# A change to a kernel

A Trainium2 kernel in raw Bass. Each change is traced through the code before it is run; then its result is given, and at the end why.

## The inputs

From the reference program:

~~~python
D_MODEL = 1024
BATCH = 1
SEQ = 512
DEPTH = 1
PLE_DIM = 256
NSA_HEADS = 8
NSA_GROUPS = 2
NSA_HPG = NSA_HEADS // NSA_GROUPS
HEAD_DIM = 64
CMP_LEN = 32
CMP_STRIDE = 16
CMP_HIDDEN = 256
SEL_LEN = 64
SEL_TOP = 16
WINDOW = 512
Q_BLOCK = 128
FORCE_SCORE = 1e4
CONV_CH = 512
CONV_WIDTH = 31
D_FF = 2816
FFN_CONV_WIDTH = 3
EPS = 1e-6
NEG = -1e30
NSA_Q = NSA_HEADS * HEAD_DIM
NSA_KV = 3 * 2 * NSA_GROUPS * HEAD_DIM
NSA_GATE = 3 * NSA_HEADS
CONV_IN = 2 * CONV_CH
MERGE = 2 * D_MODEL
N_IN = NSA_Q + NSA_KV + NSA_GATE + CONV_IN + MERGE
IN_SPLITS = (NSA_Q, NSA_Q + NSA_KV, NSA_Q + NSA_KV + NSA_GATE, NSA_Q + NSA_KV + NSA_GATE + CONV_IN)
DEPTH_2 = 2
N_MIXERS = 2
N_HEADS = 16
HEAD_DIM_2 = D_MODEL // N_HEADS
CONV_WIDTH_2 = 3
D_FF_2 = 4 * D_MODEL
N_ATTN = (DEPTH_2 + 1) // 2
N_CONV = DEPTH_2 // 2
RMS_EPS = 1e-6
NEG_INF = -1e30
_drawn_inputs = setup_inputs
def setup_inputs(seed=0):
    out = dict(first_inputs(seed))
    for name, value in second_inputs(seed + 1).items():
        if name != "x":
            out[name + "_2"] = value
    return out
def setup_inputs(seed=0):
    import zlib
    import numpy as np
    out = dict(_drawn_inputs(seed))
    spreads = {}
    factors = {'cmp_pos_k': 64.0,
     'cmp_pos_v': 8.0,
     'conv_b': 2.876,
     'conv_ln_b': 5.488,
     'b_conv_out': 3.117,
     'ffn_conv_b': 2.696,
     'g_ple': 5.619}
    for name, (base, spread) in spreads.items():
        noise = np.random.default_rng([zlib.crc32(name.encode()), seed]).standard_normal(out[name].shape)
        drawn = base * np.exp(spread * noise) if base else spread * noise
        out[name] = __import__('jax').numpy.asarray(drawn.astype(out[name].dtype))
    for name, factor in factors.items():
        out[name] = (out[name] * factor).astype(out[name].dtype)
    return out
~~~

## The kernel

This version passes the check below. Parts that the changes do not touch are left out, as marked.

~~~python
import math
from contextlib import ExitStack
import numpy as np
import concourse.bass as bass
from concourse import mybir
P = 128
S = 512
D = 1024
DC = D // P
HD = 64
NEG = -1e30
EPS = 1e-6
# ... lines 13 to 16 left out
UW = 1024
# ... lines 18 to 24 left out
QB = S // P
# ... lines 26 to 35 left out
def layout_units():
# ... lines 37 to 55 left out
    stage("fox", 24)
# ... lines 57 to 89 left out
def bank_table():
    U = layout_units()
    bank = {}
# ... lines 93 to 95 left out
        bank[glu_unit(t)] = (4, 5, 6, 0, 1, 2, 3, 0)[t]
    for n in range(4):
        bank[kv_unit(n)] = (1, 2, 3, 0)[n]
    bank[U["q0"]], bank[U["gates"]] = 2, 0
    for u in range(U["pairs"], U["mix"]):
        bank[u] = u % 2
# ... lines 102 to 109 left out
    bank.update(zip(range(U["forget"], U["fox"] + 3), (2, 4, 5, 6)))
    for u in range(U["fox"] + 3, U["fox_out"]):
        bank[u] = u % 2
    bank[U["fox"] + 5] = NB
# ... lines 114 to 118 left out
    before, holder = {}, {}
    for u in sorted(bank):
        before[u] = holder.get(bank[u])
# ... lines 122 to 153 left out
def build(nc, x_in, p_in, weights, vectors, last_gain, out):
# ... lines 155 to 158 left out
    with ExitStack() as ctx:
        def sb(name, shape, dt=F32, scope=ctx):
            tile = scope.enter_context(nc.sbuf_tensor(name, shape, dt))
            rest = -(-(-math.prod(shape[1:]) // 8) * 8) % LINE
            if rest:
                scope.enter_context(nc.sbuf_tensor(name + "_rest", [P, rest], F32))
            return tile
        def sem(name):
            return ctx.enter_context(nc.semaphore(name))
# ... lines 168 to 174 left out
        with ExitStack() as sel:
            prob_s = sb("prob_s", [P, 2, 1280], scope=sel)
# ... lines 177 to 195 left out
        conv_acc = sb("conv_acc", [P, CT, S], scope=m1)
        with ExitStack() as early:
            sb("before_glu", [P, S], scope=early)
            glu = sb("glu", [P, CT, PAD + S], scope=early)
        o_hi = sb("o_hi", [P, 4, S], F32R, m1)
        sb("end_of_glu", [P, -(-(S + CT * (PAD + S) - 4 * S) // LINE) * LINE], scope=m1)
        o_lo = sb("o_lo", [P, 4, S], F32R, m1)
        with ExitStack() as early:
            cmask = sb("cmask", [P, QB, NCP], scope=early)
            own = sb("own", [2 * NC1, P], scope=early)
            causal = sb("causal", [P, P], scope=early)
            hid = sb("hid", [2 * NC1, 2, 2 * P], scope=early)
            hid_hi = sb("hid_hi", [P, 2, 2, 2 * NC1], F32R, early)
            hid_lo = sb("hid_lo", [P, 2, 2, 2 * NC1], F32R, early)
            kv_dup = sb("kv_dup", [P, 4, S], scope=early)
            blk = sb("blk", [P, 2, 16, 2 * NC1], scope=early)
            blk_hi = sb("blk_hi", [P, 2, 16, 2 * NC1], F32R, early)
        merge = sb("merge", [P, 16, S], scope=m1)
        with ExitStack() as att:
# ... lines 215 to 221 left out
            vc_lo = sb("vc_lo", [2 * NC1, P], F32R, att)
            gates = sb("gates", [P, QB, 32], scope=att)
            q_hi = sb("q_hi", [P, 2, S], F32R, att)
            q_lo = sb("q_lo", [P, 2, S], F32R, att)
            prob_c = sb("prob_c", [P, 2, QB, 2, NC1], scope=att)
            c_stat = sb("c_stat", [P, 4, 2, QB], scope=att)
            prob_w = sb("prob_w", [P, 2, 1280], scope=att)
            stat = sb("stat", [P, 3, 2, QB], scope=att)
            with ExitStack() as early:
                blk_lo = sb("blk_lo", [P, 2, 16, 2 * NC1], F32R, early)
            pt_hi = sb("pt_hi", [P, 2, S], F32R, att)
            pt_lo = sb("pt_lo", [P, 2, S], F32R, att)
            ln_sum = sb("ln_sum", [P, S], scope=att)
        y_hi = sb("y_hi", [P, DC, S], F32R, m1)
        y_lo = sb("y_lo", [P, DC, S], F32R, m1)
        m1.close()
        M = sb("mixed", [P, DC, S])
        with ExitStack() as ff:
            h_hi = sb("h_hi", [P, 2, 8, S], F32R, ff)
            h_lo = sb("h_lo", [P, 2, 8, S], F32R, ff)
            u4 = sb("u4", [P, 4, S], scope=ff)
            p_raw = sb("p_raw", [P, 2, S], scope=ff)
            p_hi = sb("p_hi", [P, 2, S], F32R, ff)
            p_lo = sb("p_lo", [P, 2, S], F32R, ff)
        with ExitStack() as pl:
            E = sb("ple_e", [P, DC, S], scope=pl)
            G = sb("last_gain", [P, D], scope=pl)
            fin = sb("fin", [P, 20], scope=pl)
        with ExitStack() as fx:
            fq_hi = sb("fq_hi", [P, 2, S], F32R, fx)
            fq_lo = sb("fq_lo", [P, 2, S], F32R, fx)
# ... lines 253 to 260 stand in the diff
            fpt_lo = sb("fpt_lo", [P, 2, S], F32R, fx)
            with ExitStack() as early:
                logf = sb("logf", [P, 4, S], scope=early)
            fo_hi = sb("fo_hi", [P, DC, S], F32R, fx)
            fo_lo = sb("fo_lo", [P, DC, S], F32R, fx)
# ... lines 266 to 271 stand in the diff
            c3t = sb("c3t", [P, 5, S], scope=c3)
        ps = ctx.enter_context(nc.psum_tensor("ps", [P, 8, S], F32))
        w_loaded = [sem(f"w_loaded{s}") for s in range(RAW)]
        w_hi_ready = sem("w_hi_ready")
        w_ready = sem("w_ready")
        unit_done = sem("unit_done")
        group_used = sem("group_used")
        bank_free = sem("bank_free")
        vec_loaded, p_loaded, out_stored = (sem(n) for n in ("vec_loaded", "p_loaded", "out_stored"))
        x_loaded = [sem(f"x_loaded{c}") for c in range(len(X_PARTS))]
        first_loaded, first_hi, first_ready = sem("first_loaded"), sem("first_hi"), sem("first_ready")
        gain_loaded = sem("gain_loaded")
        c_pool, c_dve, c_act = sem("const_pool"), sem("const_dve"), sem("const_act")
        squared, summed = sem("squared"), sem("summed")
        ssq_done, rms_done, inv_done, bcast_done, r_done = (
            sem(f"norm_{n}") for n in ("ssq", "rms", "inverse", "broadcast", "r"))
        prep_hi, prep_lo = sem("prep_hi"), sem("prep_lo")
        post_t, post_x = sem("post_t"), sem("post_x")
        final_x = sem("final_x")
        def stage_sems(stage, *names):
            return {n: sem(f"{stage}_{n}") for n in names}
        s_glu = stage_sems("glu", "t", "sig", "pad")
        s_cmp = stage_sems("cmp", "dup", "blk", "hi", "lo", "gelu", "turned", "ghi", "glo", "out", "khi", "klo")
        s_kv = stage_sems("kv", "hi", "lo", "turned", "zero")
        s_gate = stage_sems("gate", "sig", "turned", "ready")
        s_mrg = stage_sems("merge", "sig", "conv")
        s_ln = stage_sems("ln", "sum", "mean", "cent", "sq", "acc", "var", "sd", "inv", "bc", "n", "act", "hi", "lo")
        s_mix = stage_sems("mix", "a", "b", "hi", "lo")
# ... lines 300 to 306 stand in the diff
        s_ple = stage_sems("ple", "phi", "plo", "epe", "e", "t", "sig", "g")
        s_c3 = stage_sems("c3", "t", "zz", "z2", "tap", "y", "hi")
        s_fin = stage_sems("last", "z", "sq", "bias", "root", "inv", "turned", "g", "out")
        last_gain_loaded = sem("last_gain_loaded")
        def vcol(name, i, n=1):
            return vec[:, ds(i + VEC[name], n)]
        def norm2_col(layer, which, i):
            return vec[:, ds(i + (VEC["norm2"] + (layer * 6 + which) * DC), 1)]
        def in_two_parts(n):
            return n >= 4 and n % 2 == 0
        def copies(n):
            return n if n <= 3 else (n + 3) // 2
        TURN_BANKS = [BANK[U["ple2"] + 2 + i] for i in (1, 2, 3)] + [NB] + [BANK[U["ple2"] + 6 + i] for i in range(4)]
        block = ctx.enter_context(nc.Block())
        @block.sync
        def _(sp):
            def load(u):
                slot = u % RAW
                if u >= RAW:
                    sp.wait_ge(w_ready, u - RAW + 1)
                sp.dma_start(w_raw[:, slot:slot + 1, :].rearrange("p a n -> p (a n)"),
                             weights[ds(u, 1)].rearrange("a p n -> (a p) n")).then_inc(w_loaded[slot], 16)
            def load_x(c):
                a, b = X_PARTS[c]
                sp.dma_start(X[:, a:b, :], x_in[:, a:b, :]).then_inc(x_loaded[c], 16)
            load_x(0)
            sp.dma_start(w_raw[:, 0, UW // 2:UW], weights[0, :, UW // 2:UW]).then_inc(w_loaded[0], 16)
            load_x(1)
            load(1)
            load_x(2)
            load_x(3)
# ... lines 338 to 350 left out
        def _(pool):
# ... lines 352 to 366 left out
            for n, (first, base) in enumerate(((0, 0), (32, 0), (64, -1), (96, -1))):
                rows = head_sel[first:first + 32, :]
                pool.wait_ge(c_pool, 10 + n)
                pool.affine_select(out=rows, in_=rows, compare_op=ALU.not_equal, fill=1.0, base=base,
                                   pattern=[[-2, 8]], channel_multiplier=1).then_inc(c_pool, 1)
            for g in range(2):
                cols = own[:, g * HD:(g + 1) * HD]
                pool.affine_select(out=cols, in_=cols, compare_op=ALU.is_ge, fill=0.0, base=(NC1 - 1, -NC1)[g],
                                   pattern=[[0, HD]], channel_multiplier=(-1, 1)[g]).then_inc(c_pool, 1)
            pool.wait_ge(c_pool, 16)
            def low(u):
                slot = u % RING
                pool.wait_ge(w_hi_ready, u + 1)
                pool.tensor_tensor(w_lo[:, slot, :], w_raw[:, u % RAW, :], w_hi[:, slot, :].bitcast(F32),
                                   ALU.subtract).then_inc(w_ready, 1)
# ... lines 382 to 387 left out
            for half in range(2):
                cols = slice(half * UW // 2, (half + 1) * UW // 2)
                pool.wait_ge(first_hi if half == 0 else w_hi_ready, 1)
                pool.tensor_tensor(w_lo[:, 0, cols], w_raw[:, 0, cols], w_hi[:, 0, cols].bitcast(F32),
                                   ALU.subtract).then_inc(first_ready if half == 0 else w_ready, 1)
            u = 1
            for n, u0, embed in ((5, U["forget"], False), (7, U["mlp1_up0"], False), (9, U["ple1"] + 2, True),
                                 (11, U["conv3"], False), (13, U["mlp2_up0"], False), (15, U["ple2"] + 2, True)):
                while u < u0 + (2 if embed else 3):
                    low(u)
                    u += 1
                add_squares(n, 1, 3)
                if embed:
                    low(u)
                    u += 1
                add_squares(n, 3, 4)
                low(u)
                add_squares(n, 4, 6)
                low(u + 1)
                add_squares(n, 6, DC)
                u += 2
            while u < U["end"]:
                low(u)
# ... lines 411 to 416 left out
        def _(pe):
# ... lines 418 to 518 left out
            def hidden(kv, i):
                uu = hidden_unit(kv, i)
                if i == 0:
                    pe.wait_ge(s_cmp["lo"], kv + 1)
# ... lines 523 to 537 left out
            def values_turn(j):
                pe.wait_ge(bank_free, kv_unit(2 + j) + 1)
                if j:
                    pe.wait_ge(s_kv["lo"], 4)
# ... lines 542 to 564 left out
            for half in range(2):
                cols = slice(2 * P + half * P, 2 * P + (half + 1) * P)
                mm = three(ps[0:2 * NC1, 5, 0:P], hid_hi[:, 1, half, :], w_hi[:, uu % RING, cols], hid_lo[:, 1, half, :],
                           w_lo[:, uu % RING, cols], half == 0, half == 1)
# ... lines 569 to 575 left out
            def head_scores(A, s, qi, terms):
# ... lines 577 to 579 left out
                qs = slice(qi * P, n)
                for t, (a, b) in enumerate(terms):
                    for hd in range(2):
                        rows = slice(hd * HD, (hd + 1) * HD)
                        pe.matmul(ps[:, 2 + hd, 0:n], a[rows, qs], b[rows, 0:n], start=t == 0, stop=False)
# ... lines 585 to 587 left out
            def head_turn(A, y, kb, probs):
                if y:
                    pe.wait_ge(A["lo"], y)
                for hd in range(2):
                    for qi in range(kb, QB):
                        off = P_OFF[qi] + kb * P
                        mm = pe.transpose(ps[:, 4 + hd, qi * P:(qi + 1) * P], probs[:, hd, off:off + P], ident[:])
                mm.then_inc(A["turned"], 1)
            def head_values(A, y, kb, vh, vl, start, stop):
                pe.wait_ge(A["lo"], y + 1)
                for hd in range(2):
                    for t, (v, w) in enumerate(((vh, pt_hi), (vh, pt_lo), (vl, pt_hi))):
                        mm = pe.matmul(ps[:, 6, kb * P:S], v[:, hd, kb, :], w[:, hd, kb * P:S], start=start and t == 0 and hd == 0,
                                       stop=stop and t == 2 and hd == 1)
                mm.then_inc(A["pv"], 1)
# ... lines 603 to 608 left out
            def cmp_scores(p):
# ... lines 610 to 614 left out
                for qi in range(QB):
                    qs = slice(qi * P, (qi + 1) * P)
                    for t, (q, k) in enumerate(((q_hi, kc_hi), (q_hi, kc_lo), (q_lo, kc_hi))):
                        for hd in range(2):
                            rows = slice(hd * HD, (hd + 1) * HD)
                            mm = pe.matmul(ps[:, 2 + hd, qi * NCP:(qi + 1) * NCP], q[rows, p % 2, qs], k[rows, :],
                                           start=False, stop=t == 2 and qi == QB - 1)
                mm.then_inc(s_cs["scores"], 1)
            def cmp_turn(p):
                pe.wait_ge(A1["lo"], 9 * p + 4)
# ... lines 625 to 628 left out
            def cmp_values(p):
                pe.wait_ge(A1["lo"], 9 * p + 5)
                pe.matmul(ps[:, 6, :], vc_hi[:], pt_hi[0:2 * NC1, 0, :], start=False, stop=False)
                pe.matmul(ps[:, 6, :], vc_hi[:], pt_lo[0:2 * NC1, 0, :], start=False, stop=False)
                pe.matmul(ps[:, 6, :], vc_lo[:], pt_hi[0:2 * NC1, 0, :], start=False, stop=False).then_inc(A1["pv"], 1)
# ... lines 634 to 641 left out
            def turn(b, kb):
                if kb == 0:
                    pe.wait_ge(A1["probs"], 2 * QB * (b + 1))
                head_turn(A1, event(b) + kb, kb, (prob_s, prob_w)[b % 2])
            def values(b, kb):
                if b % 2 == 0 and kb == 0 and b:
                    pe.wait_ge(A1["olo"], b // 2)
                head_values(A1, event(b) + kb, kb, vv_hi[:, :, b % 2], vv_lo[:, :, b % 2], b % 2 == 0 and kb == 0, b % 2 == 1 and kb == QB - 1)
            pe.wait_ge(c_act, 5)
            pe.wait_ge(s_kv["lo"], 6)
# ... lines 652 to 712 left out
            pe.wait_ge(s_ln["lo"], 4)
# ... lines 714 to 718 left out
            def mixed_here(k):
                pe.wait_ge(s_mix["lo"], k + 1)
# ... lines 721 to 743 left out
            def embed_tiles(n, t0, t1):
                for t in range(t0, t1):
# ... lines 746 to 752 left out
                    for k in range(2):
# ... lines 754 to 756 left out
                        else:
                            wh, wl = (w[:, uu % RING, k * S:(k + 1) * S] for w in (w_hi, w_lo))
                            ph, pl_ = (x[:, k, m * P:(m + 1) * P] for x in (p_hi, p_lo))
                            mm = three(ps[:, BANK[u], :], ph, wh, pl_, wl, k == 0, k == 1)
# ... lines 761 to 774 left out
            def idle(u0, n):
                for _ in range(n):
                    pe.matmul(ps[:, BANK[u0], :], ident_r[:], ident_r[:].unsqueeze(1).to_broadcast([P, QB, P]), start=True, stop=True)
# ... lines 778 to 788 left out
            u0 = U["fox"]
# ... lines 790 to 795 left out
            def fox_here(k):
                pe.wait_ge(A2["olo"], CREDIT + 2 * k + 2)
            def fill_out(k):
                group(U["fox_out"], k, k + 1, fo_hi, fo_lo, fox_here)
            pe.wait_ge(r_done, copies(5))
            fill(ahead)
            def fox_pair(p):
                par = p % 2
                q, k = (fq_hi[:, par, :], fq_lo[:, par, :]), (fk_hi[:, par, :], fk_lo[:, par, :])
                def scores(qi):
                    e, n = 8 * p + 2 * qi, (qi + 1) * P
                    pe.wait_ge(A2["exps"], e + 2)
                    qs = slice(qi * P, n)
                    for t, (a, b) in enumerate(((q[0][:, qs], k[0]), (q[0][:, qs], k[1]), (q[1][:, qs], k[0]), (ones_r, c_head))):
                        for hd in range(2):
                            rows = slice(hd * HD, (hd + 1) * HD)
                            pe.matmul(ps[:, 2 + hd, 0:n], a[rows, :], b[rows, 0:n], start=t == 0, stop=False)
                    for hd in range(2):
                        pe.matmul(ps[:, 2 + hd, qs], ident_r[:], causal_r[:], start=False, stop=True).then_inc(A2["scores"], 1)
                def v_turn():
                    pe.wait_ge(bank_free, u0 + 3 * p + 3)
                    pe.wait_ge(A2["lo"], CREDIT + 8 * p)
                    for tb in range(QB):
                        mm = pe.transpose(ps[:, 4, tb * P:(tb + 1) * P], fv[:, 0, tb * P:(tb + 1) * P], ident[:])
                    mm.then_inc(A2["vturned"], 1)
                def turn(hd, kb):
                    e = 8 * p + 4 * hd + kb
                    pe.wait_ge(A2["lo"], e + 1)
                    if kb == 0:
                        pe.wait_ge(A2["probs"], CREDIT + 8 * p + 7 + hd)
                    for qi in range(kb, QB):
                        off = P_OFF[qi] + kb * P
                        mm = pe.transpose(ps[:, 4 + kb % 2, qi * P:(qi + 1) * P], fprob[:, hd, off:off + P], ident[:])
                    mm.then_inc(A2["turned"], 1)
                def pv(hd, kb):
# ... lines 831 to 839 stand in the diff
                    elif i < DC - 1:
                        fill_out(i)
                pe.wait_ge(bank_free, u0 + 3 * p + 2)
                pe.wait_ge(A2["crow"], p + 1)
                scores(0); more(0)
# ... lines 845 to 851 stand in the diff
                pe.wait_ge(A2["olo"], p * 2 + 2)
                if p == 0:
                    pe.wait_ge(bank_free, u0 + 6)
                pv(1, 0); turn(1, 2); more(8); pv(1, 1); turn(1, 3); more(9); pv(1, 2); more(10); pv(1, 3); more(11)
            for p in range(8):
                fox_pair(p)
            for _ in range(6):
                pe.matmul(ps[:, 2, :], ident_r[:], ident_r[:].unsqueeze(1).to_broadcast([P, QB, P]), start=True, stop=True)
            u0 = U["fox_out"]
            group(u0, DC - 1, DC, fo_hi, fo_lo, fox_here)
            for u in range(u0 + GROUPS[u0], U["mlp1_up0"]):
                unit(u, fo_hi, fo_lo)
            between(6, U["mlp1_up0"], (0, 2), 10)
            def mlp(n, norm_n, prep):
                for kind, p in ffn_order(len(FF2_PARTS)):
                    u0 = U[f"mlp{n}_{kind}{p}"]
                    if kind == "up" and p == 0:
                        group_and_norm(u0, norm_n, prep)
                        for u in range(u0 + GROUPS[u0], u0 + DC):
                            unit(u)
                    elif kind == "up":
                        for u in range(u0, u0 + DC):
                            unit(u)
                    else:
                        hidden0 = U[f"mlp{n}_up{p}"]
                        def hidden_here(k, hidden0=hidden0):
                            pe.wait_ge(bank_free, hidden0 + k + 1)
                        for u in range(u0, u0 + DC):
                            unit(u, h_hi[:, p % 2], h_lo[:, p % 2], DC, hidden_here if u == u0 else None)
            def embed_and_gate(n, norm_n, prep):
                pe.wait_ge(s_ple["plo"], n + 1)
# ... lines 883 to 947 left out
        def _(dve):
# ... lines 949 to 953 left out
            def low(out, x, hi, done):
                dve.tensor_tensor(out, x, hi.bitcast(F32), ALU.subtract).then_inc(done, 1)
# ... lines 956 to 975 left out
            for n, key in enumerate(("exps", "lo", "olo", "probs")):
                dve.memset(token[:, n + 1:n + 2], 0.0).then_inc(A2[key], CREDIT)
            dve.memset(token[:, 9:10], 0.0).then_inc(s_mrg["sig"], CREDIT)
            dve.wait_ge(c_dve, 1)
            for t in (vv_hi, vv_lo):
                for hd in range(2):
                    other = t[:, hd, :, :, (1 - hd) * HD:(2 - hd) * HD].rearrange("p a b c -> p (a b) c")
                    dve.tensor_scalar(other, ones[:, 0:HD].unsqueeze(1).to_broadcast([P, 2 * QB, HD]), 0.0, None,
# ... lines 984 to 1015 left out
            def blocks(kv, pos):
                for g in range(2):
                    src = kv_dup[:, 2 * kv + g, :].rearrange("p (c s) -> p s c", s=16)
                    for half in range(2):
                        o = blk[:, kv, 8 * half:8 * half + 8, g * NC1:(g + 1) * NC1]
                        at = VEC[pos] + 8 * half
                        dve.tensor_tensor(o, src[:, 0:16:2, half:half + NC1],
                                          vec[:, at:at + 8].unsqueeze(2).to_broadcast([P, 8, NC1]), ALU.add).then_inc(s_cmp["blk"], 1)
            def block_low(kv):
                dve.wait_ge(s_cmp["hi"], kv + 1)
                low(blk_lo[:, kv], blk[:, kv], blk_hi[:, kv], s_cmp["lo"])
            def hidden_low(kv):
                dve.wait_ge(s_cmp["ghi"], kv + 1)
                low(hid_lo[:, kv], ps[:, 6, kv * P:(kv + 1) * P].rearrange("p (a b) -> p a b", b=64)[:, :, 0:2 * NC1], hid_hi[:, kv],
# ... lines 1030 to 1033 left out
            def keys(j):
                kv_scaled(j, T[:, j:j + 1, :])
                dve.wait_ge(s_kv["hi"], j + 1)
                low(kk_lo[:, j, :], T[:, j, :], kk_hi[:, j, :], s_kv["lo"])
            def values_low(j):
                dve.wait_ge(s_kv["hi"], 4 + 2 * j)
                for hd in range(2):
                    cols = slice(hd * HD, (hd + 1) * HD)
                    low(vv_lo[:, hd, j, :, cols], ps[:, 3, :].rearrange("p (a b) -> p a b", b=P)[:, :, cols],
                        vv_hi[:, hd, j, :, cols], s_kv["lo"])
            dve.wait_ge(s_glu["pad"], 1)
            for j in range(4):
                uu = U["cmp_in"] + j
                dve.wait_ge(unit_done, uu + 1)
                dve.tensor_tensor(kv_dup[0:HD, j, :], ps[0:HD, BANK[uu], :], R[0:HD, 0, :], ALU.mult).then_inc(s_cmp["dup"], 1)
                dve.tensor_tensor(kv_dup[HD:P, j, 0:S - 1], ps[HD:P, BANK[uu], 1:S], R[HD:P, 0, 1:S], ALU.mult).then_inc(bank_free, 1)
# ... lines 1050 to 1080 left out
            def query_low(p):
                dve.wait_ge(A1["qhi"], p + 1)
                dve.scalar_tensor_tensor(q_lo[:, p % 2:p % 2 + 1, :], bank(query_unit(p)), HD ** -0.5,
# ... lines 1084 to 1093 left out
            for g in range(2):
                rows = slice(g * HD, (g + 1) * HD)
                low(kc_lo[rows, 0:NC1], ps[rows, 4, g * NC1:(g + 1) * NC1], kc_hi[rows, 0:NC1], s_cmp["klo"])
            dve.wait_ge(s_cmp["khi"], 3)
            dve.tensor_tensor(vc_lo[:], ps[0:2 * NC1, 5, 0:P], vc_hi[:].bitcast(F32), ALU.subtract).then_inc(s_cmp["klo"], 2)
            dve.wait_ge(s_kv["lo"], 2)
# ... lines 1100 to 1111 left out
            def split_turned(A, e, b, pt, kb):
                dve.wait_ge(A["hi"], e + 1)
                low(pt[1][:, b, kb * P:S], ps[:, 4 + b, kb * P:S], pt[0][:, b, kb * P:S], A["lo"])
# ... lines 1115 to 1125 left out
            def head_low(A, y, kb):
                dve.wait_ge(A["hi"], y + 1)
                low(pt_lo[:, :, kb * P:S], ps[:, 4:6, kb * P:S], pt_hi[:, :, kb * P:S], A["lo"])
# ... lines 1129 to 1143 left out
            def cmp_peak(p):
# ... lines 1145 to 1150 left out
                dve.tensor_tensor(prob_heads[p % 2], sc, c_stat[:, 0].unsqueeze(3).to_broadcast([P, 2, QB, NC1]),
                                  ALU.subtract).then_inc(s_cs["sub"], 1)
            def cmp_normalise(p):
# ... lines 1154 to 1164 left out
                dve.tensor_tensor(prob_heads[p % 2], prob_heads[p % 2], c_stat[:, 3].unsqueeze(3).to_broadcast([P, 2, QB, NC1]),
                                  ALU.mult).then_inc(s_cs["probs"], 1)
            def cmp_low(p):
                dve.wait_ge(A1["hi"], 9 * p + 5)
                low(pt_lo[0:2 * NC1, 0, :], ps[0:2 * NC1, 4, :], pt_hi[0:2 * NC1, 0, :], A1["lo"])
            def event(b):
                return 9 * (b // 2) + 5 * (b % 2)
            def out_low(p):
                dve.wait_ge(A1["ohi"], p + 1)
                low(o_lo[:, p, :], ps[:, 6, :], o_hi[:, p, :], A1["olo"])
# ... lines 1175 to 1188 left out
            for j in range(9):
                p, br, b = j // 2, j % 2, j - 1
                for i in range(QB):
# ... lines 1192 to 1207 left out
                    if b >= 0:
                        if i == 0 and b % 2:
                            cmp_low(b // 2)
                        elif i == 0 and b:
                            out_low(b // 2 - 1)
# ... lines 1213 to 1226 left out
            out_low(3)
# ... lines 1228 to 1232 left out
            for ct in range(CT):
# ... lines 1234 to 1236 left out
                if ct >= 1:
                    dve.wait_ge(s_ln["hi"], ct)
                    low(xg_lo[:, ct - 1, :], acc4[ct - 1], xg_hi[:, ct - 1, :], s_ln["lo"])
            dve.wait_ge(s_ln["hi"], CT)
            low(xg_lo[:, CT - 1, :], acc4[CT - 1], xg_hi[:, CT - 1, :], s_ln["lo"])
            def mix(m, sigmoids):
# ... lines 1243 to 1251 left out
                dve.wait_ge(s_mix["hi"], m + 1)
                low(y_lo[:, m:m + 1, :], T[:, j:j + 1, :], y_hi[:, m:m + 1, :], s_mix["lo"])
# ... lines 1254 to 1270 left out
            def p_low(n):
                dve.wait_ge(s_ple["phi"], n + 1)
                low(p_lo[:], p_raw[:], p_hi[:], s_ple["plo"])
# ... lines 1274 to 1346 left out
            u0 = U["fox"]
            def fox_scaled(n):
                if n % 3 < 2:
                    scaled(u0 + n, bank(u0 + n), A2["qk"])
                else:
                    scaled(u0 + n, fv[:])
            def fox_low(n):
                p, which, par = n // 3, n % 3, n // 3 % 2
                if which == 0:
                    dve.wait_ge(A2["qkhi"], 2 * p + 1)
                    dve.scalar_tensor_tensor(fq_lo[:, par:par + 1, :], bank(u0 + n), HD ** -0.5, fq_hi[:, par:par + 1, :].bitcast(F32),
                                             ALU.mult, ALU.subtract).then_inc(bank_free, 1)
                elif which == 1:
                    dve.wait_ge(A2["qkhi"], 2 * p + 2)
                    low(fk_lo[:, par:par + 1, :], bank(u0 + n), fk_hi[:, par:par + 1, :], bank_free)
# ... lines 1362 to 1373 left out
            dve.wait_ge(s_fg["act"], 3)
            dve.wait_ge(s_fg["dve"], 2)
            dve.tensor_tensor(f0, f2, f1, ALU.subtract).then_inc(s_fg["dve"], 1)
            dve.wait_ge(s_fg["dve"], 3)
            dve.tensor_tensor_scan(c_rows[:], f3, f0, 0.0, ALU.mult, ALU.add).then_inc(s_fg["dve"], 1)
            dve.wait_ge(s_fg["act"], 4)
            dve.wait_ge(s_fg["dve"], 4)
            for first in (32, 96):
                rows = slice(first, first + 32)
                low(c_rows[rows, :], c_rows[rows, :], c_hi[rows, :], s_fg["dve"])
            dve.wait_ge(s_fg["dve"], 6)
            dve.tensor_scalar(c_head[:], c_rows[:], head_sel[:, 0:1], None, ALU.mult).then_inc(A2["crow"], 1)
            counted = [3, 3]
            def fox_evict(p, i):
                if p == 7:
                    return
                while counted[1] < counted[0]:
                    fox_low(counted[1])
                    counted[1] += 1
                ended = 5 if (p, i) == (0, 0) else fox_made(p, i) // DC
                while counted[0] < ended:
                    fox_scaled(counted[0])
                    counted[0] += 1
            def fox_pair(p):
                e0 = 8 * p
                def mx(qi):
                    for hd in range(2):
                        peak(A2, e0 + 2 * qi + hd, hd, fstat, qi, 2 + hd)
                def nrm(qi):
                    for hd in range(2):
                        e = e0 + 2 * qi + hd
# ... lines 1405 to 1410 stand in the diff
                    low(fo_lo[rows, p:p + 1, :], ps[rows, 6 + hd:7 + hd, :], fo_hi[rows, p:p + 1, :], A2["olo"])
                def evict(i):
                    fox_evict(p, i)
# ... lines 1414 to 1430 stand in the diff
                counted[0] += 1
            while counted[1] < counted[0]:
                fox_low(counted[1])
                counted[1] += 1
            for p in range(8):
                fox_pair(p)
            def branch_out(u0, n):
                for m in range(DC):
                    dve.wait_ge(unit_done, u0 + m + 1)
                    dve.wait_ge(squared, DC * (n - 1) + m + 1)
                    if m:
                        add_square(n, m)
                    copy_to(M, m, u0 + m)
            def post(k, n, layer, which, after, prep=None):
                norm_inverse(n)
                dve.wait_ge(bcast_done, n)
                def branch(m):
                    dve.scalar_tensor_tensor(after[m % 2], M[:, m:m + 1, :], norm2_col(layer, which, m), ps[:, NB:NB + 1, :],
                                             ALU.mult, ALU.mult).then_inc(post_t, 1)
                def add(m):
                    dve.wait_ge(post_t, DC * k + m + 1)
                    dve.tensor_tensor(X[:, m:m + 1, :], X[:, m:m + 1, :], after[m % 2], ALU.add).then_inc(post_x, 1)
                for m in range(DC):
                    branch(m)
                    if prep is not None and m > 1:
                        prep_low(prep[0], m - 2, norm2_col(prep[1], prep[2], m - 2))
                    add(m)
                if prep is not None:
                    for m in (DC - 2, DC - 1):
                        prep_low(prep[0], m, norm2_col(prep[1], prep[2], m))
                    norm_inverse(n + 1)
# ... lines 1462 to 1466 left out
            def mlp(k):
                for kind, p in ffn_order(len(FF2_PARTS)):
                    u0 = U[f"mlp{k + 1}_{kind}{p}"]
                    if kind == "up":
                        for m in range(DC):
# ... lines 1472 to 1475 left out
                            dve.wait_ge(s_mlp["hi"], n + 1)
                            low(h_lo[:, p % 2, m:m + 1, :], t, h_hi[:, p % 2, m:m + 1, :], bank_free)
# ... lines 1478 to 1494 left out
            for m in range(DC):
# ... lines 1496 to 1510 left out
                dve.wait_ge(s_c3["hi"], m + 1)
# ... lines 1512 to 1546 left out
        def _(act):
            def copy_hi(out, x, done, scale=1.0):
                act.activation(out, x, ACT.Copy, scale=scale).then_inc(done, 1)
            split = [0]
            def highs(n):
                for u in range(split[0], min(n, U["end"])):
# ... lines 1553 to 1556 left out
                    act.activation(w_hi[:, u % RING, :], w_raw[:, u % RAW, :], ACT.Copy).then_inc(w_hi_ready, 1)
# ... lines 1558 to 1573 left out
            def prep_high(m, g):
                act.activation(xg_hi[:, m:m + 1, :], X[:, m:m + 1, :], ACT.Copy, scale=g).then_inc(prep_hi, 1)
# ... lines 1576 to 1578 left out
            def norm_copy(n):
                act.wait_ge(bcast_done, n)
                act.activation(R[:, 0, :], ps[:, NB, :], ACT.Copy).then_inc(r_done, 1)
# ... lines 1582 to 1584 left out
            act.activation(token[:, 13:14], eps_col[:], ACT.Copy).then_inc(c_act, 1)
            act.wait_ge(gain_loaded, 16)
            for m in range(DC):
                act.wait_ge(x_loaded[[a <= m < b for a, b in X_PARTS].index(True)], 16)
                prep_high(m, vcol("g_mix", m))
                if m == 0:
                    for half in range(2):
                        cols = slice(half * UW // 2, (half + 1) * UW // 2)
                        act.wait_ge(first_loaded if half == 0 else w_loaded[0], 16)
                        act.activation(w_hi[:, 0, cols], w_raw[:, 0, cols], ACT.Copy).then_inc(first_hi if half == 0 else w_hi_ready, 1)
# ... lines 1595 to 1601 left out
            act.activation(ident_r[:], ident[:], ACT.Copy).then_inc(c_act, 1)
            act.activation(causal_r[:], causal[:], ACT.Copy).then_inc(c_act, 1)
            act.activation(cmp_mask_r[:], cmask[:], ACT.Copy).then_inc(c_act, 1)
            act.activation(ones_r[:], ones[:], ACT.Copy).then_inc(c_act, 1)
# ... lines 1606 to 1613 left out
            def block_high(kv):
                act.wait_ge(s_cmp["blk"], 4 * (kv + 1))
                copy_hi(blk_hi[:, kv], blk[:, kv], s_cmp["hi"])
# ... lines 1617 to 1619 left out
            def hidden_high(kv):
                act.wait_ge(s_cmp["turned"], kv + 1)
                copy_hi(hid_hi[:, kv], ps[:, 6, kv * P:(kv + 1) * P].rearrange("p (a b) -> p a b", b=64)[:, :, 0:2 * NC1], s_cmp["ghi"])
            def keys(j):
                taken(kv_unit(j))
                copy_hi(kk_hi[:, j, :], T[:, j, :], s_kv["hi"])
            def values_high(j):
                act.wait_ge(s_kv["turned"], j + 1)
                for hd in range(2):
                    cols = slice(hd * HD, (hd + 1) * HD)
                    copy_hi(vv_hi[:, hd, j, :, cols], ps[:, 3, :].rearrange("p (a b) -> p a b", b=P)[:, :, cols], s_kv["hi"])
# ... lines 1631 to 1655 left out
            def query_high(p):
# ... lines 1657 to 1659 left out
                copy_hi(q_hi[:, p % 2:p % 2 + 1, :], bank(u), A1["qhi"], HD ** -0.5)
# ... lines 1661 to 1664 left out
            for g in range(2):
                rows = slice(g * HD, (g + 1) * HD)
                copy_hi(kc_hi[rows, 0:NC1], ps[rows, 4, g * NC1:(g + 1) * NC1], s_cmp["khi"])
            act.wait_ge(s_cmp["out"], 3)
            copy_hi(vc_hi[:], ps[0:2 * NC1, 5, 0:P], s_cmp["khi"])
# ... lines 1670 to 1676 left out
            def turned_hi(A, e, b, pt, kb):
                act.wait_ge(A["turned"], e + 1)
                copy_hi(pt[:, b, kb * P:S], ps[:, 4 + b, kb * P:S], A["hi"])
# ... lines 1680 to 1684 left out
            def head_high(A, y, kb):
                act.wait_ge(A["turned"], y + 1)
                copy_hi(pt_hi[:, :, kb * P:S], ps[:, 4:6, kb * P:S], A["hi"])
# ... lines 1688 to 1699 left out
            def cmp_high(p):
                act.wait_ge(A1["turned"], 9 * p + 5)
                copy_hi(pt_hi[0:2 * NC1, 0, :], ps[0:2 * NC1, 4, :], A1["hi"])
            def event(b):
                return 9 * (b // 2) + 5 * (b % 2)
            def out_high(p):
                act.wait_ge(A1["pv"], 9 * (p + 1))
                copy_hi(o_hi[:, p, :], ps[:, 6, :], A1["ohi"])
# ... lines 1708 to 1740 left out
            for ct in range(CT):
# ... lines 1742 to 1744 left out
                copy_hi(xg_hi[:, ct, :], conv_acc[:, ct, :], s_ln["hi"])
# ... lines 1746 to 1748 left out
            def mix(m):
                taken(U["mix"] + m)
                copy_hi(y_hi[:, m:m + 1, :], T[:, m % 2:m % 2 + 1, :], s_mix["hi"])
# ... lines 1752 to 1761 left out
            def p_high(n):
                act.wait_ge(p_loaded, 16 * (n + 1))
                copy_hi(p_hi[:], p_raw[:], s_ple["phi"])
# ... lines 1765 to 1772 left out
            for kind, p in ffn_order(len(FF1_PARTS)):
                u0 = U[f"ffn_{kind}{p}"]
                base = sum(FF1_PARTS[:p])
                if kind == "up":
                    for m in range(FF1_PARTS[p]):
# ... lines 1778 to 1792 left out
                        copy_hi(h_hi[:, p % 2, m:m + 1, :], gate, s_ffn["hhi"])
# ... lines 1794 to 1803 left out
            def embed_tiles(n, t0, t1):
                for t in range(t0, t1):
# ... lines 1806 to 1809 left out
                    act.activation(E[:, t:t + 1, :], bank(U[f"ple{n}"] + 2 + t % 4), ACT.Copy).then_inc(s_ple["e"], 1)
# ... lines 1811 to 1854 left out
            highs(U["forget"] + 1 + RING)
            u0 = U["fox"]
            def fox_high(n):
                p, which, par = n // 3, n % 3, n // 3 % 2
                highs(u0 + n + 1 + RING)
                if which < 2:
                    act.wait_ge(A2["qk"], 2 * p + which + 1)
                    copy_hi((fq_hi, fk_hi)[which][:, par:par + 1, :], bank(u0 + n), A2["qkhi"], (HD ** -0.5, 1.0)[which])
            taken(U["forget"])
            f0, f1, f2, f3 = (logf[:, n, :] for n in range(4))
            act.activation(f2, f0, ACT.Abs, bias=vec[:, VEC["b_forget"]:VEC["b_forget"] + 1]).then_inc(s_fg["act"], 1)
            act.wait_ge(s_fg["act"], 1)
            act.activation(f2, f2, ACT.Exp, scale=-1.0).then_inc(s_fg["act"], 1)
            fox_high(0)
            fox_high(1)
            act.wait_ge(s_fg["act"], 2)
            act.activation(f2, f2, ACT.Ln, bias=ones[:, 0:1]).then_inc(s_fg["act"], 1)
            fox_high(2)
            act.wait_ge(s_fg["dve"], 4)
            act.activation(c_hi[:], c_rows[:], ACT.Copy).then_inc(s_fg["act"], 1)
            split_up_to = [3]
            def fox_evict(p, i):
                if p == 7:
                    return
                while split_up_to[0] < fox_made(p, i) // DC:
                    fox_high(split_up_to[0])
                    split_up_to[0] += 1
            def fox_pair(p):
                e0 = p * 8
                def ex(qi):
                    for hd in range(2):
# ... lines 1886 to 1906 stand in the diff
            for p in range(8):
                fox_pair(p)
            def post(k, n, u0, layer, which, embed=None):
                def made(m):
                    act.wait_ge(post_x, DC * k + m + 1)
                    if embed is not None and m < 4:
                        embed_tiles(embed, *((3, 5), (5, 7), (7, 8), (8, 8))[m])
                        highs(u0 + (1, 2, 2, 3)[m])
                if embed is not None:
                    embed_tiles(embed, 0, 2)
                norm_root(n)
                if embed is not None:
                    embed_tiles(embed, 2, 3)
                before_group(n + 1, u0, lambda m: norm2_col(layer, which, m), made)
            def branch_out(u0, n):
                for m in range(DC):
                    act.wait_ge(unit_done, u0 + m + 1)
                    square_in_bank(n, bank(u0 + m), m)
                    highs(u0 + m + 1 + RING)
            def mlp(k):
                for kind, p in ffn_order(len(FF2_PARTS)):
                    u0 = U[f"mlp{k + 1}_{kind}{p}"]
                    if kind == "up":
                        for m in range(DC):
                            n = 32 * k + 8 * p + m
                            highs(u0 + (lead(m) if p == 0 else m + 1 + RING))
                            act.wait_ge(s_mlp["t"], n + 1)
                            act.activation(T2[:, m % 2:m % 2 + 1, :], bank(u0 + m), ACT.Relu).then_inc(s_mlp["r"], 1)
                            act.wait_ge(s_mlp["s"], n + 1)
                            copy_hi(h_hi[:, p % 2, m:m + 1, :], bank(u0 + m), s_mlp["hi"])
                    elif p < len(FF2_PARTS) - 1:
# ... lines 1938 to 1953 left out
            for m in range(DC):
                highs(u0 + ((8, 9)[m] if m < 2 else 3 * m + 3 + RING))
                act.wait_ge(s_c3["zz"], m + 1)
                act.activation(c3t[:, 4:5, :], bank(u0 + 3 * m + 1), ACT.Copy, scale=vcol("conv3_w", m + 2 * DC)).then_inc(s_c3["z2"], 1)
                act.wait_ge(s_c3["y"], m + 1)
                copy_hi(cy_hi[:, m:m + 1, :], bank(u0 + 3 * m), s_c3["hi"])
# ... lines 1960 to 1996 left out
def _pack(w, rows=None, cols=None):
    w = w if cols is None else w[:, cols]
# ... lines 1999 to 2002 left out
def _weights(a):
# ... lines 2004 to 2016 left out
    dup = [w_in[:, kv0 + i * P + g * HD:kv0 + i * P + (g + 1) * HD] for i in range(2) for g in range(2)]
# ... lines 2018 to 2022 left out
    heads = np.concatenate([np.arange(g * 256 + p * HD, g * 256 + (p + 1) * HD) for p in range(4) for g in range(2)])
# ... lines 2024 to 2026 left out
    add("cmp_out", np.concatenate([_pack(np.concatenate([k2, k2], 1)), np.tile(v2.reshape(2, P, 1, HD), (1, 1, 2, 1)).transpose(1, 0, 2, 3).reshape(1, P, 2 * P)], -1))
# ... lines 2028 to 2034 left out
    for kind, p in ffn_order(len(FF1_PARTS)):
        r = slice(P * sum(FF1_PARTS[:p]), P * sum(FF1_PARTS[:p + 1]))
# ... lines 2037 to 2044 left out
    add("fox", inter(_pack(w[:, :D]), _pack(w[:, D:2 * D]), _pack(w[:, 2 * D:3 * D])))
    add("fox_out", _pack(a["w_attn_out_2"][0]))
    for n in (1, 2):
# ... lines 2048 to 2051 left out
        for kind, p in ffn_order(len(FF2_PARTS)):
            r = slice(p * D, (p + 1) * D)
# ... lines 2054 to 2065 left out
def _vectors(a):
    v = np.zeros((P, NVEC), np.float32)
    def put(name, cols):
        v[:cols.shape[0], VEC[name]:VEC[name] + cols.shape[1]] = cols
# ... lines 2070 to 2102 left out
~~~

## The check

Each version is built for the chip and then run in the instruction-level simulator with its race detector on. The run must end, and the outputs must be finite and agree with the reference within bounds. A version can fail by a data race, a semaphore race, a deadlock, NaN or inf, wrong values, a read of memory that it has not written, or a refusal by the build. The simulator fills memory that was never written with NaN and refuses most reads of bytes that still belong to an earlier tile.

## Change 1, to the kernel above

~~~diff
--- before.py
+++ after.py
@@ -253,8 +253,7 @@
             fk_hi = sb("fk_hi", [P, 2, S], F32R, fx)
             fk_lo = sb("fk_lo", [P, 2, S], F32R, fx)
             fv = sb("fv", [P, 1, S], scope=fx)
-            fv_hi = sb("fv_hi", [P, QB, P], F32R, fx)
-            fv_lo = sb("fv_lo", [P, QB, P], F32R, fx)
+            fv_both = sb("fv_both", [P, 2, QB, P], F32R, fx)
             fprob = sb("fprob", [P, 2, 1280], scope=fx)
             fstat = sb("fstat", [P, 3, 2, QB], scope=fx)
             fpt_hi = sb("fpt_hi", [P, 2, S], F32R, fx)
@@ -266,6 +265,7 @@
             c_rows = sb("c_rows", [P, S], scope=fx)
             c_hi = sb("c_hi", [P, S], F32R, fx)
             c_head = sb("c_head", [P, S], F32R, fx)
+            fo_rest = sb("fo_rest", [P, S], scope=fx)
         with ExitStack() as c3:
             cy_hi = sb("cy_hi", [P, DC, S], F32R, c3)
             cy_lo = sb("cy_lo", [P, DC, S], F32R, c3)
@@ -300,7 +300,7 @@
         att_names = ("scores", "peak", "exps", "inv", "probs", "turned", "hi", "lo", "pv", "ohi", "olo")
         A1 = stage_sems("nsa", *att_names, "q", "qhi")
         s_cs = stage_sems("cmp_att", "scores", "sub", "exp", "stat", "probs")
-        A2 = stage_sems("fox", *att_names, "qk", "qkhi", "vturned", "vhi", "vlo", "crow")
+        A2 = stage_sems("fox", *att_names, "qk", "qkhi", "vturned", "vhi", "vlo", "crow", "orest", "osum")
         s_fg = stage_sems("forget", "dve", "act")
         s_ffn = stage_sems("ffn", "tap", "conv", "t2", "gelu", "h", "hhi", "t")
         s_mlp = stage_sems("mlp", "t", "r", "s", "hi")
@@ -831,9 +831,8 @@
                     pe.wait_ge(A2["lo"], 8 * p + 4 * hd + kb + 1 + CREDIT)
                     o = ps[:, 6 + hd, kb * P:S]
                     ph, pl = (t[:, kb % 2, kb * P:S] for t in (fpt_hi, fpt_lo))
-                    pe.matmul(o, fv_hi[:, kb, :], ph, start=kb == 0, stop=False)
-                    pe.matmul(o, fv_hi[:, kb, :], pl, start=False, stop=False)
-                    pe.matmul(o, fv_lo[:, kb, :], ph, start=False, stop=kb == QB - 1).then_inc(A2["pv"], 1)
+                    pe.matmul(o, fv_both[:, hd, kb, :], ph, start=kb == 0, stop=False)
+                    pe.matmul(o, fv_both[:, hd, kb, :], pl, start=False, stop=kb == QB - 1).then_inc(A2["pv"], 1)
                 def more(i):
                     if p < 7:
                         fill(FOX_FILL[p][i])
@@ -845,7 +844,7 @@
                 scores(1); v_turn(); more(1)
                 scores(2); more(2)
                 scores(3); more(3)
-                pe.wait_ge(A2["vlo"], p + 1)
+                pe.wait_ge(A2["vlo"], 2 * p + 2)
                 pe.wait_ge(A2["olo"], p * 2 + 1)
                 turn(0, 0); turn(0, 1); more(4); pv(0, 0); turn(0, 2); more(5); pv(0, 1); turn(0, 3); more(6); pv(0, 2)
                 turn(1, 0); pv(0, 3); turn(1, 1); more(7)
@@ -1405,6 +1404,11 @@
                         normalise(A2, e, e, hd, fstat, fprob[:, hd, :], qi)
                 def lo(hd, kb):
                     split_turned(A2, e0 + 4 * hd + kb, kb % 2, (fpt_hi, fpt_lo), kb)
+                def out_sum(p, hd):
+                    rows = slice(hd * HD, (hd + 1) * HD)
+                    o = ps[rows, 6 + hd:7 + hd, :]
+                    dve.wait_ge(A2["orest"], 2 * p + hd + 1)
+                    dve.tensor_tensor(o, o, fo_rest[rows].unsqueeze(1), ALU.add).then_inc(A2["osum"], 1)
                 def out_low(p, hd):
                     rows = slice(hd * HD, (hd + 1) * HD)
                     dve.wait_ge(A2["ohi"], 2 * p + hd + 1)
@@ -1414,17 +1418,23 @@
                 mx(0)
                 if p:
                     fox_evict(p - 1, 11)
+                    out_sum(p - 1, 1)
+                nrm(0)
+                mx(1)
+                if p:
                     out_low(p - 1, 1)
-                nrm(0)
-                mx(1); evict(0); nrm(1)
-                dve.wait_ge(A2["vhi"], p + 1)
-                low(fv_lo[:], ps[:, 4, :].rearrange("p (a b) -> p a b", b=P), fv_hi[:], A2["vlo"])
+                evict(0); nrm(1)
+                dve.wait_ge(A2["vhi"], 2 * p + 2)
+                for hd in range(2):
+                    cols, other = (slice(x * HD, (x + 1) * HD) for x in (hd, 1 - hd))
+                    low(fv_both[:, hd, :, other], ps[:, 4, :].rearrange("p (a b) -> p a b", b=P)[:, :, cols], fv_both[:, hd, :, cols], A2["vlo"])
                 mx(2); evict(1); nrm(2)
                 mx(3); evict(2); nrm(3)
                 evict(3)
-                lo(0, 0); lo(0, 1); evict(4); lo(0, 2); evict(5); lo(0, 3); evict(6); lo(1, 0); out_low(p, 0); lo(1, 1); evict(7)
+                lo(0, 0); lo(0, 1); evict(4); lo(0, 2); evict(5); lo(0, 3); evict(6); lo(1, 0); out_sum(p, 0); lo(1, 1); out_low(p, 0); evict(7)
                 lo(1, 2); evict(8); lo(1, 3); evict(9); evict(10)
                 if p == 7:
+                    out_sum(7, 1)
                     out_low(7, 1)
             while counted[0] < 5:
                 fox_scaled(counted[0])
@@ -1886,21 +1896,32 @@
                         exps(A2, e0 + 2 * qi + hd, hd, fstat, fprob[:, hd, :], qi, 2 + hd)
                 def hi(hd, kb):
                     turned_hi(A2, e0 + (4 * hd + kb), kb % 2, fpt_hi, kb)
-                def out_hi(hd):
+                def out_rest(hd):
+                    rows, other = (slice(x * HD, (x + 1) * HD) for x in (hd, 1 - hd))
+                    act.wait_ge(A2["pv"], e0 + 4 * (hd + 1))
+                    act.activation(fo_rest[rows], ps[other, 6 + hd, :], ACT.Copy).then_inc(A2["orest"], 1)
+                def out_hi(p, hd):
                     rows = slice(hd * HD, (hd + 1) * HD)
-                    act.wait_ge(A2["pv"], e0 + 4 * (hd + 1))
+                    act.wait_ge(A2["osum"], 2 * p + hd + 1)
                     copy_hi(fo_hi[rows, p:p + 1, :], ps[rows, 6 + hd:7 + hd, :], A2["ohi"])
                 def evict(i):
                     fox_evict(p, i)
-                ex(0); ex(1); evict(0)
+                ex(0)
+                if p:
+                    out_hi(p - 1, 1)
+                ex(1); evict(0)
                 act.wait_ge(A2["vturned"], p + 1)
-                copy_hi(fv_hi[:], ps[:, 4, :].rearrange("p (a b) -> p a b", b=P), A2["vhi"])
+                for hd in range(2):
+                    cols = slice(hd * HD, (hd + 1) * HD)
+                    copy_hi(fv_both[:, hd, :, cols], ps[:, 4, :].rearrange("p (a b) -> p a b", b=P)[:, :, cols], A2["vhi"])
                 ex(2); evict(1); ex(3)
                 if p < 7:
                     act.activation(c_head[:], c_rows[:], ACT.Copy, scale=head_sel[:, p + 1:p + 2]).then_inc(A2["crow"], 1)
                 evict(2); evict(3)
-                hi(0, 0); hi(0, 1); evict(4); hi(0, 2); evict(5); hi(0, 3); evict(6); hi(1, 0); out_hi(0); hi(1, 1); evict(7)
-                hi(1, 2); evict(8); hi(1, 3); evict(9); evict(10); out_hi(1); evict(11)
+                hi(0, 0); hi(0, 1); evict(4); hi(0, 2); evict(5); hi(0, 3); evict(6); hi(1, 0); out_rest(0); hi(1, 1); out_hi(p, 0); evict(7)
+                hi(1, 2); evict(8); hi(1, 3); evict(9); evict(10); out_rest(1); evict(11)
+                if p == 7:
+                    out_hi(7, 1)
             while split_up_to[0] < (3 * DC + FOX_AHEAD) // DC:
                 fox_high(split_up_to[0])
                 split_up_to[0] += 1
~~~

### Trace

1. The diff, in order.
 - Allocation: `fv_hi` and `fv_lo` (2 KiB per partition each) become `fv_both` [P, 2, QB, P] (4 KiB).
 - `fo_rest` [P, S] (2 KiB) is added last in `fx`.
 - Semaphores: `orest` and `osum` join A2.
 - PE `pv`: three matmuls become two, with stationary `fv_both[:, hd, kb, :]`. The `vlo` wait becomes 2p+2.
 - DVE: new `out_sum`; `out_low(p-1, 1)` moves behind `mx(1)`; the `vhi` wait becomes 2p+2; the value lows become two writes.
 - ACT: `out_hi` is split into `out_rest` and `out_hi(p, hd)`; the value highs become two writes; head 1's `out_hi` moves into the next pair.

2. Space and names. `fx` in KiB: fq/fk 16, fv 2, fv_both 4, fprob 10, fstat about 0.1, fpt 8, fo_hi and fo_lo 32 (`logf` is closed first), c rows 6, fo_rest 2, so about 80.1. `ff` opens from the same base, after `mixed`, and needs 32+32+8+4+4+4 = 84. The peak is not raised. `sb` makes names of the form name + "_rest", but no tensor is called "fo", so "fo_rest" is unique. Semaphores written out come to roughly 150, under the 256 on the core, of which some are reserved.

3. What does `fo_rest` overlay? At about 78.1 to 80.1 KiB it covers the end of `p_hi` (76 to 80) and about 0.1 KiB of `p_lo`. `c_head` (76.1 to 78.1) already overwrites `p_hi`, and `c_rows` and `c_hi` overwrite `p_raw`, so a p split cannot have been live across this stage. Afterwards, an ACT write of `p_hi` follows `out_hi(7, 1)`, which waits for `osum` 16. A DVE write of `p_lo` follows `out_sum(7, 1)`, which waits for `orest` 16. Both old uses of `fo_rest` are complete by then: DVE's own last read is covered by `out_low(7, 1)`, which waits for `ohi` 16, raised behind ACT's wait for `osum` 16.

4. The arithmetic, head 0. ACT puts V-high in columns 0:64 of `fv_both[:, 0]`; DVE puts V-low of the same head in 64:128, since `low(fv_both[:, hd, :, other], ...[:, :, cols], fv_both[:, hd, :, cols], ...)` reads `cols` for both operands. Output rows 0:64 get high·(ph+pl), and rows 64:128 get low·(ph+pl). `out_rest(0)` copies rows 64:128 of bank 6 into `fo_rest[0:64]`, and `out_sum` adds it to rows 0:64. Head 1 mirrors this in bank 7. The only new term is low·pl, which brings the result closer to the exact product. All 128 columns are written before use.

5. Shapes and legality. The value copies are [128, 4, 64] on all sides; `values_high` and `values_low` use the same sliced rearrange, and `values_low` the same sliced bitcast. `out_rest` is [64, 512] to [64, 512], starting at 64 and 0 or the reverse; an input and an output starting in different quadrants are ordinary in the Trainium skill's Vector engine model, but for ScalarE it does not say in so many words. `out_sum` has one PSUM input, one SBUF input and a 4-byte PSUM output, [64, 1, 512] each. The Trainium skill's PSUM page allows one PSUM tensor input for VectorE and fp32 writes, so the in-place add is legal.

6. Can bank 4 be touched by two engines during the value split? ACT waits `vturned` p+1, then makes two `vhi` increments. DVE waits 2p+2, hence for both copies. PE waits `vlo` 2p+2 before `turn(0, 0)` overwrites bank 4. For p=0 the values are 2 and 2; for p=3, 8 and 8; for p=7, 16 and 16. No intermediate count releases anyone.

7. Can ACT overwrite `fv_both` while pair p-1's `pv` reads it? Its wait on `vturned` p+1 is met by the transposes in `v_turn`, issued after `pv(1, 3)`. The skill's TensorE page states that matmuls complete in program order, and transposes are matmuls. DVE's low reads of the old highs completed before PE passed its `vlo` wait. Reuse is ordered.

8. The output chain for head 0 of pair p: the `pv` count is still one per `pv` call, so `out_rest(0)` waits for 8p+4, meaning `pv(0, 3)`. Then `orest` 2p+1 admits `out_sum`, `osum` 2p+1 admits `out_hi`, and `ohi` 2p+1 admits `out_low`. Bank 6 is therefore handed ACT, DVE, ACT, DVE with a semaphore each time. Head 1 uses 2p+2 throughout. Each counter is raised by one engine in the order (0,0), (0,1), (1,0), ..., (7,1).

9. When does PE reuse banks 6 and 7? The definition of CREDIT is unseen, but the printed waits fit 2: `scores(qi)` waits `exps` 8p+2qi+2, meaning all 8p+2qi earlier ones. With that, `olo` 2p+1 before `pv(0, 0)` covers `out_low(p-1, 0)`, and `olo` 2p+2 before `pv(1, 0)` covers `out_low(p-1, 1)`. For p=1: counts 3 and 4 mean one and two finished outputs. `out_low` remains last in each bank's chain, so the new accesses are covered.

10. Is `fo_rest` overwritten early? `out_rest(0)` of pair p+1 writes rows 0:64 after ACT passed `out_hi(p, 0)`, which waited for the read. Rows 64:128 are last read by `out_sum(p, 1)`; ACT's `out_hi(p, 1)` early in pair p+1 waits for it, well ahead of the next `out_rest(1)`. No overwrite is possible.

11. Deadlock at a pair boundary. ACT: `out_rest(1)`, `evict(11)`, `ex(0)`, `out_hi(p-1, 1)`, `ex(1)`. DVE: `mx(0)`, `fox_evict(p-1, 11)`, `out_sum(p-1, 1)`, `nrm(0)`, `mx(1)`, `out_low(p-1, 1)`, `evict(0)`. `ex(0)` needs only `mx(0)`; `out_sum` needs the earlier `out_rest`; `out_hi` needs `out_sum`; `mx(1)` needs `scores(1)`, which needs `exps` from `ex(0)`; `out_low` needs `out_hi`, already behind `ex(0)`. Every arrow points backward. PE does not need that `olo` until `pv(1, 0)`; in pair 7 `fill_out(6)` needs it, after `scores(3)`.

12. Mid-pair. PE: `turn(1, 0)`, `pv(0, 3)`, `turn(1, 1)`, `more(7)`, then the `olo` wait. `pv(0, 3)` needs `lo(0, 3)`, and `turn(1, 1)` needs 8p+4 lows; both precede `out_sum`. ACT's `out_rest(0)` follows `hi(1, 0)` and waits only for `pv(0, 3)`. DVE's `lo(1, 1)` then waits for `hi(1, 1)`, fed by `turn(1, 1)`. There is no loop.

13. The end. In pair 7 ACT runs `out_rest(1)`, then `out_hi(7, 1)`; DVE runs `out_sum(7, 1)`, then `out_low(7, 1)`. `group(u0, DC - 1, DC, ..., fox_here)` waits for CREDIT + 16, all sixteen outputs. The count closes exactly.

14. Weighing: no fault was found. The riskiest new access is the in-place `out_sum` on a PSUM bank shared with ACT, closed by `dve.wait_ge(A2["orest"], 2 * p + hd + 1)` before it and `act.wait_ge(A2["osum"], 2 * p + hd + 1)` after it. Remaining doubt lies in unprinted lines that might count `vhi` or `vlo`. The forecast is a pass.

Verdict before the run: it passes the check (chance of passing: 88 in 100).

### Result

The version passed the check. It also gave the right result on a Trainium2 chip.

## Why change 1 passed

A near version failed with a data race:

~~~text
PsumBankConflict: PSUM bank conflict (core 0): DVE READ(ps) and the earlier Activation READ(ps) both use PSUM bank 4, partitions 0-31, and nothing orders them: the earlier instruction is Activation instruction #516 and engine DVE is only synchronized with Activation instructions through #515.
Prior Instruction I-17546 : ACT Activation out=[dt.float32r@fv_both_set+576:[[1024, 128], [128, 4], [1, 64]]] in=[dt.float32@ps_set+2112:[[4096, 128], [128, 4], [1, 64]], 0, 1, 0] func=ActivationFunctionType.Copy  update:S[fox_vhi]++1
[cut]
~~~

From that version to this one:

~~~diff
--- before.py
+++ after.py
@@ -1425,7 +1425,7 @@
                     out_low(p - 1, 1)
                 evict(0); nrm(1)
+                dve.wait_ge(A2["vhi"], 2 * p + 2)
                 for hd in range(2):
                     cols, other = (slice(x * HD, (x + 1) * HD) for x in (hd, 1 - hd))
-                    dve.wait_ge(A2["vhi"], 2 * p + hd + 1)
                     low(fv_both[:, hd, :, other], ps[:, 4, :].rearrange("p (a b) -> p a b", b=P)[:, :, cols], fv_both[:, hd, :, cols], A2["vlo"])
                 mx(2); evict(1); nrm(2)
~~~

The easiest place to break is the value split, now two ACT copies and two DVE subtractions that all read PSUM bank 4. `dve.wait_ge(A2["vhi"], 2 * p + 2)`, placed before the loop, holds DVE out until both of the pair's copies have finished.

The near version waited inside the loop for `2 * p + hd + 1`, so the subtraction for `hd` 0 could start at count 2p+1, with the second copy still reading. The message fits. `ps_set+2112` is 4·512+64, bank 4 at column 64, and `fv_both_set+576` is 512+64. That makes I-17546 the `hd` 1 copy, #516, while DVE is synchronized only through #515. The DVE read is not named; it is likely the subtraction for `hd` 0.

The two read different columns, so per-head data readiness was satisfied. The rule is the Trainium skill's PSUM page: two engines on one bank and quadrant collide, reads against reads included, raising an error and returning mostly wrong data. The message agrees. The near version on a chip: not run.

Afterwards `pe.wait_ge(A2["vlo"], 2 * p + 2)` keeps `turn(0, 0)` off the bank, and the `orest` and `osum` waits serialize banks 6 and 7.

The trace in hindsight. The forecast was right. Step 6 decided it: it asked whether two engines could meet on bank 4 and closed it with both copies counted, 2 and 2 at p=0, 8 and 8 at p=3, 16 and 16 at p=7. Step 14 ranked the in-place `out_sum` as riskiest; the near run shows the value split can fail too.



Steps 9, 11 and 12 rest on CREDIT being 2, inferred from printed waits. Steps 2 and 3 take offsets without the unseen rounding constant. The passing result supports those readings without proving them, and settles step 14's doubt about unseen `vhi` or `vlo` waits in the simulator. The right result on the chip settles step 5's open point: ScalarE copied between rows starting at 64 and 0.

To carry over. When one PSUM read is split into per-head pieces on two engines, check that every piece the first reads from that bank and quadrant is ordered against the second engine's reads, not just the piece whose data it needs: reads of different columns still collide.
